# A change to a kernel

A Trainium2 kernel in Tile for eight cores. Each change is traced through the code before it is run; then its result is given, and at the end why.

## The inputs

From the reference program:

~~~python
D_MODEL = 1024
BATCH = 1
SEQ = 512
DEPTH = 2
N_MIXERS = 2
N_HEADS = 16
HEAD_DIM = D_MODEL // N_HEADS
ATTN_WIDTH = N_HEADS * HEAD_DIM
Q_BLOCK = 128
POOL_WINDOWS = (2, 4, 8, 16)
N_POOL_GROUPS = len(POOL_WINDOWS)
POOL_GROUP_DIM = D_MODEL // N_POOL_GROUPS
D_FF = ((8 * D_MODEL // 3 + 255) // 256) * 256
N_ATTN_LAYERS = (DEPTH + 1) // 2
N_POOL_LAYERS = DEPTH // 2
EPS = 1e-6
kernel_name = "stickbreak_pool_interleaved_trunk"
_drawn_inputs = setup_float32
def setup_float32(seed: int = 0) -> dict:
    key = jax.random.key(0)
    ks = jax.random.split(key, 12)
    f32 = jnp.float32
    x = jax.random.normal(ks[0], (BATCH, SEQ, D_MODEL), f32)
    mix_norm = 1.0 + 0.02 * jax.random.normal(ks[1], (DEPTH, D_MODEL), f32)
    ffn_norm = 1.0 + 0.02 * jax.random.normal(ks[2], (DEPTH, D_MODEL), f32)
    attn_w_qkv = jax.random.normal(ks[3], (N_ATTN_LAYERS, D_MODEL, 3 * ATTN_WIDTH), f32) * D_MODEL ** -0.5
    attn_q_norm = 1.0 + 0.02 * jax.random.normal(ks[4], (N_ATTN_LAYERS, HEAD_DIM), f32)
    attn_k_norm = 1.0 + 0.02 * jax.random.normal(ks[5], (N_ATTN_LAYERS, HEAD_DIM), f32)
    attn_w_o = jax.random.normal(ks[6], (N_ATTN_LAYERS, ATTN_WIDTH, D_MODEL), f32) * ATTN_WIDTH ** -0.5
    pool_w = jax.random.normal(ks[7], (N_POOL_LAYERS, N_POOL_GROUPS, POOL_GROUP_DIM, POOL_GROUP_DIM), f32) * POOL_GROUP_DIM ** -0.5
    pool_scale = 1.0 + 0.02 * jax.random.normal(ks[8], (N_POOL_LAYERS, D_MODEL), f32)
    ffn_w_gu = jax.random.normal(ks[9], (DEPTH, D_MODEL, 2 * D_FF), f32) * D_MODEL ** -0.5
    ffn_w_down = jax.random.normal(ks[10], (DEPTH, D_FF, D_MODEL), f32) * D_FF ** -0.5
    return {"x": x, "mix_norm": mix_norm, "ffn_norm": ffn_norm,
            "attn_w_qkv": attn_w_qkv, "attn_q_norm": attn_q_norm, "attn_k_norm": attn_k_norm,
            "attn_w_o": attn_w_o, "pool_w": pool_w, "pool_scale": pool_scale,
            "ffn_w_gu": ffn_w_gu, "ffn_w_down": ffn_w_down}
def setup_float32(seed=0):
    import zlib
    import numpy as np
    out = dict(_drawn_inputs(seed))
    spreads = {}
    factors = {'mix_norm': 2.856,
     'ffn_norm': 3.239,
     'attn_q_norm': 8.0,
     'attn_k_norm': 8.0,
     'pool_scale': 5.133}
    for name, (base, spread) in spreads.items():
        noise = np.random.default_rng([zlib.crc32(name.encode()), seed]).standard_normal(out[name].shape)
        drawn = base * np.exp(spread * noise) if base else spread * noise
        out[name] = __import__('jax').numpy.asarray(drawn.astype(out[name].dtype))
    for name, factor in factors.items():
        out[name] = (out[name] * factor).astype(out[name].dtype)
    return out
def setup_inputs():
    return {k: jnp.asarray(v).astype(jnp.bfloat16) for k, v in setup_float32(0).items()}
~~~

## The kernel

This version passes the check below. Parts that the changes do not touch are left out, as marked.

~~~python
import numpy as np
import ml_dtypes
from concourse import mybir, bass
BF = mybir.dt.bfloat16
F16 = mybir.dt.float16
F32 = mybir.dt.float32
ALU = mybir.AluOpType
AF = mybir.ActivationFunctionType
GROUPS = [list(range(8))]
P = 128
D = 1024
S = 512
NC_ = 8
H = 2
T = S // H
OWN = T // NC_
HALO = 16
NB = OWN // 16
PW = OWN + HALO
FF = 2816
FC = FF // NC_
FT = [(0, 128), (128, 128), (256, 96)]
EPS = 1e-6
I32 = mybir.dt.int32
RSQRT_MAGIC = 0x5F3759DF
RS_LEAD = -5.0 / 16.0
WINDOWS = (2, 4, 8, 16)
PIECES = [(i, i + 256) for i in range(0, D, 256)]
def input_shard_spec():
    core = ("core_a", "core_b", "hbm")
    return {
        "attn_w_o": (None, core, None),
        "ffn_w_down": (None, core, None),
    }
def _bf_consts():
    ident = np.eye(128, dtype=np.float32)
# ... lines 37 to 47 left out
def _core_tables():
    out = np.zeros((NC_, OWN, H * 4 * PW), np.float32)
    for c in range(NC_):
        for h in range(H):
            k = h * T + c * OWN + np.arange(OWN)
            t = h * T + c * OWN + np.arange(PW)
            for g, w in enumerate(WINDOWS):
                d = t[None, :] - k[:, None]
                m = ((d >= 0) & (d < w)) / np.minimum(t + 1, w)[None, :] - (d == 0)
                out[c, :, (h * 4 + g) * PW:(h * 4 + g + 1) * PW] = RS_LEAD * m
    return out.reshape(NC_ * OWN, -1)
def kernel(tc, ins, outs):
# ... lines 60 to 62 left out
    W = cst_np.shape[1]
    cst_d = nc.inline_tensor(cst_np.astype(ml_dtypes.bfloat16), name="cst_bf")
    tab_np = _core_tables()
    TW = tab_np.shape[1]
    tab_d = nc.inline_tensor(tab_np, name="core_tab")
    ENG = mybir.EngineType
# ... lines 69 to 73 left out
    ):
        x_sb = wk.tile([P, 4, D], BF, name="x_sb", tag="big")
        def load_x(eng, b):
            eng.dma_start(out=x_sb[:, b, :], in_=x[0, b * 128:(b + 1) * 128, :])
        wraw = wk.tile([P, 8, 384], BF, name="wraw", tag="big")
        wqkv = sb.tile([P, 8, 384], F16, name="wqkv")
        wsrc = ins["attn_w_qkv"][0].rearrange("(c p) e -> p c e", p=P)
        def load_w(i):
            nc.sync.dma_start(out=wraw[:, :, i * 128:(i + 1) * 128], in_=wsrc[:, :, bass.ds(pid * 128 + i * 1024, 128)])
        cst = sb.tile([P, W], BF, name="cst")
# ... lines 84 to 92 left out
        load_w(2)
        ident = cst[:, 0:128]
        upper = cst[:, 128:256]
        blk64 = cst[:, 256:384]
# ... lines 97 to 99 left out
        prm = sb.tile([44, P], BF, name="prm")
        mixn = sb.tile([16, P], BF, name="mixn")
        nc.scalar.dma_start(out=mixn[:], in_=ins["mix_norm"][:, :].rearrange("l (c p) -> (l c) p", p=P))
        for r, name in ((32, "attn_q_norm"), (33, "attn_k_norm")):
            nc.gpsimd.dma_start(out=prm[r:r + 1, :].rearrange("o (i d) -> o i d", i=2), in_=ins[name][:, :].unsqueeze(1).broadcast_to([1, 2, 64]))
        nc.gpsimd.dma_start(out=prm[16:32, :], in_=ins["ffn_norm"][:, :].rearrange("l (c p) -> (l c) p", p=P))
        nc.gpsimd.memset(prm[0:16, :], 0.0)
        nc.scalar.preload_act_table_set("natural_log_exp_and_others")
        xres = [sb.tile([OWN, D], BF, name=f"xres{h}") for h in range(H)]
        tab = sb.tile([OWN, TW], F32, name="tab")
        nc.sync.dma_start(out=tab[:], in_=tab_d[bass.ds(pid * OWN, OWN), :])
        wo = sb.tile([P, D], BF, name="wo")
# ... lines 112 to 114 left out
        wgu = [sb.tile([P, 8, 2 * FC], BF, name=f"wgu{l}") for l in range(2)]
        wdn = [sb.tile([P, 3, D], BF, name=f"wdn{l}") for l in range(2)]
        wp_raw = wk.tile([P, 8, 256], BF, name="wp_raw", tag="big")
        wp = sb.tile([P, 8, 256], F16, name="wp")
        psc = sb.tile([P, D], BF, name="psc")
        def ffn_pieces(l):
            src = ins["ffn_w_gu"][l].rearrange("(c p) f -> p c f", p=P)
            res = []
            for g in range(2):
                for q in range(2):
                    res.append((wgu[l][:, 4 * q:4 * q + 4, g * FC:(g + 1) * FC], src[:, 4 * q:4 * q + 4, bass.ds(pid * FC + g * FF, FC)]))
            res.append((wdn[l][:, 0:2, :], ins["ffn_w_down"][l, 0:256, :].rearrange("(k p) d -> p k d", p=P)))
            res.append((wdn[l][0:96, 2, :], ins["ffn_w_down"][l, 256:352, :]))
            return res
        for o, i_ in ffn_pieces(0):
            nc.sync.dma_start(out=o, in_=i_)
        nc.sync.dma_start(out=wp_raw[:], in_=ins["pool_w"][0].rearrange("g (k p) e -> p (g k) e", p=P))
        nc.sync.dma_start(out=psc[:], in_=ins["pool_scale"][:, :].broadcast_to([P, D]))
        later = ffn_pieces(1)
        def load_later(inst):
            o, i_ = later.pop(0)
            dma = nc.sync.dma_start(out=o, in_=i_)
            tc.add_manual_dep(dma.ins, inst.ins.name, mybir.DependencyInfo(mybir.DependencyClass.Sync, mybir.DependencyReason.DATA), reason="keep the queues free")
        ones = sb.tile([P, S], BF, name="ones")
        nc.vector.memset(ones[:], 1.0)
        oned = sb.tile([P, P], BF, name="oned")
        nc.vector.memset(oned[:], 1.0 / D)
        eps_hi = float(np.float32(EPS / P).astype(ml_dtypes.bfloat16))
        eps_lo = float(np.float32(EPS / P - eps_hi).astype(ml_dtypes.bfloat16))
        epst = [sb.tile([P, P], BF, name=f"epst{i}") for i in range(2)]
        for t, v in zip(epst, (eps_hi, eps_lo)):
            nc.vector.memset(t[:], v)
        xr_bank = [ps.tile([P, 512], F32, name=f"xr{h}") for h in range(H)]
        xr = [t[:, 0:8 * OWN].rearrange("p (c t) -> p c t", c=8) for t in xr_bank]
        def keep_clock(n, start=False):
            for i in range(2 * n):
                nc.tensor.matmul(xr_bank[1][:, 256:512], lhsT=ones[:, 0:128], rhs=ones[:, 0:256], start=start and i == 0, stop=True, skip_group_check=True)
        keep_clock(5, True)
        def rsqrt_act(out, in_, bias=0.0):
            nc.scalar.activation(out, in_, AF.Ln, bias=bias)
            return nc.scalar.activation(out, out, AF.Exp, scale=-0.5)
        ss = sb.tile([P, 4], F32, name="ss")
        xT = sb.tile([P, 8, S], BF, name="xT")
        def square(b):
            junk = wk.tile([P, D], BF, name="junk", bufs=1)
            nc.scalar.activation(junk[:], x_sb[:, b, :], AF.Square, accum_out=ss[:, b:b + 1])
        def turn(b):
            t_ps = ps.tile([P, 8, P], BF, name="t_ps", tag="mm", bufs=6)
            for c in range(8):
                nc.tensor.transpose(t_ps[:, c, :], x_sb[:, b, c * 128:(c + 1) * 128], ident)
            dst = xT[:, :, b * 128:(b + 1) * 128]
            nc.vector.tensor_copy(dst, t_ps[:])
        for b in range(2):
            square(b)
            turn(b)
        prm_ps = ps.tile([P, 64], BF, name="prm_ps", tag="mm", bufs=6)
        nc.tensor.transpose(prm_ps[:, 0:16], mixn[:], ident[0:16, 0:16])
        prc = sb.tile([P, 34], F32, name="prc")
        nc.vector.tensor_copy(prc[:, 0:16], prm_ps[:, 0:16])
        pid_t = nc.tensor.partition_id()
        gmix = [prc[:, 8 * l:8 * l + 8] for l in range(2)]
        gsc = sb.tile([P, 32], F32, name="gsc")
        gmix1s = gsc[:, 8:16]
        gffns = [gsc[:, 16 + 8 * l:24 + 8 * l] for l in range(2)]
        qg = prc[:, 32:33]
        kg = sb.tile([P, 2], F32, name="kg")
        nc.vector.memset(kg[:], 0.0)
        def scale_act(i, chunks):
            for c in chunks:
                cs = slice(i * 128, (i + 1) * 128)
                nc.scalar.activation(wqkv[:, c, cs], wraw[:, c, cs], AF.Copy, scale=gmix[0][:, c:c + 1])
        def scale_w(eng, i, chunks=range(8)):
            for c in chunks:
                cs = slice(i * 128, (i + 1) * 128)
                eng.tensor_scalar(wqkv[:, c, cs], wraw[:, c, cs], gmix[0][:, c:c + 1], None, op0=ALU.mult)
        ms = sb.tile([P, 4], F32, name="ms")
        rx = sb.tile([P, 4], F32, name="rx")
        epsb = sb.tile([P, 4, P], BF, name="epsb")
        qT = [sb.tile([P, 4, 64], F16, name=f"qT{h}") for h in range(H)]
        kT = [sb.tile([P, S], F16, name=f"kT{hd}") for hd in range(2)]
        sqk = wk.tile([P, S], BF, name="sqk", bufs=1)
        sqq = [wk.tile([P, T], BF, name="sqq") for h in range(H)]
        rk = wk.tile([P, S], F32, name="rk", bufs=1)
        rq = [wk.tile([P, T], F32, name="rq") for h in range(H)]
        pk = ps.tile([P, S], F32, name="pk", tag="mm", bufs=6)
        pqa = ps.tile([P, T], F32, name="pqa", tag="mm", bufs=6)
        pq = [pqa[:], xr_bank[1][:, 0:T]]
        xTh = xT.rearrange("p c (b h q) -> p c b h q", b=4, h=2)
        def proj_k(lo, hi, cs=range(8)):
            for c in cs:
                nc.tensor.matmul(pk[:, lo:hi], lhsT=wqkv[:, c, 128:256], rhs=xT[:, c, lo:hi], start=c == 0 and lo == 0, stop=c == 7, skip_group_check=True)
        def proj_q(h, cs):
            for c in cs:
                nc.tensor.matmul(pq[h], lhsT=wqkv[:, c, 0:128], rhs=xTh[:, c, :, h, :], start=c == 0, stop=c == 7, skip_group_check=True)
        def mean_eps(pm, w, o):
            for b in range(4):
                nc.tensor.matmul(pm[:, b * w:(b + 1) * w], lhsT=epsb[:, b, :], rhs=ident[:, o:o + w], start=b == 0, stop=False, skip_group_check=True)
        def mean_sq(pm, sq):
            nc.tensor.matmul(pm[:], lhsT=blk64, rhs=sq[:], start=False, stop=True, skip_group_check=True)
        scale_w(nc.vector, 1, range(0, 5))
# ... lines 215 to 227 left out
        for hd in range(2):
            r = slice(64 * hd, 64 * hd + 64)
            nc.vector.tensor_scalar(kg[r, hd:hd + 1], prc[r, 33:34], 0.125, None, op0=ALU.mult)
        nc.vector.tensor_scalar(epsb[:], ms[:].unsqueeze(2).broadcast_to([P, 4, P]), EPS, None, op0=ALU.mult)
        scale_w(nc.vector, 0, range(3, 8))
        scale_act(0, range(3))
        nc.scalar.activation(sqk[:], pk[:], AF.Square)
        rsqrt_act(rx[:], ms[:])
        scale_w(nc.gpsimd, 2)
        nc.gpsimd.tensor_scalar(gsc[:], prc[:, 0:32], RS_LEAD, None, op0=ALU.mult)
        pmk = ps.tile([P, S], F32, name="pmk", tag="mm", bufs=6)
        proj_q(0, range(0, 3))
# ... lines 240 to 243 left out
        nc.scalar.activation(sqq[0][:], pq[0], AF.Square)
        nc.scalar.activation(rk[:], rk[:], AF.Exp, scale=-0.5)
        pmq = ps.tile([P, T], F32, name="pmq", tag="mm", bufs=6)
        mean_eps(pmq, 64, 0)
# ... lines 248 to 252 left out
        def put_q(h):
            nc.vector.scalar_tensor_tensor(qT[h].rearrange("p b q -> p (b q)"), pq[h], qg, rq[h][:], op0=ALU.mult, op1=ALU.mult)
        def put_k(hd):
            nc.vector.scalar_tensor_tensor(kT[hd][:], pk[:], kg[:, hd:hd + 1], rk[:], op0=ALU.mult, op1=ALU.mult)
        put_k(0)
        put_q(0)
        put_k(1)
        raw = sb.tile([P, T], F32, name="qraw")
        nc.vector.tensor_copy(raw[:], pq[1])
        pq[1] = raw[:]
        def q_b():
            pmq = ps.tile([P, T], F32, name="pmq", tag="mm", bufs=6)
            mean_eps(pmq, 64, 64)
            mean_sq(pmq, sqq[1])
            return pmq
        def proj_v():
            pv = ps.tile([P, 4, 128], F32, name="pv", tag="mm", bufs=6)
            for b in range(4):
                for c in range(8):
                    nc.tensor.matmul(pv[:, b, :], lhsT=xT[:, c, b * 128:(b + 1) * 128], rhs=wqkv[:, c, 256:384],
                                     start=b == 0 and c == 0, stop=b == 3 and c == 7, skip_group_check=True)
            return pv
        v_sb = sb.tile([P, 4, 128], BF, name="v_sb")
        def evac_v(pv):
            for b in range(4):
                nc.vector.tensor_scalar(v_sb[:, b, :], pv[:, b, :], rx[:, b:b + 1], None, op0=ALU.mult)
        recv = [[sb.tile([P, NB, D], BF, name=f"recv{e}{h}") for h in range(H)] for e in range(3)]
        hall = [[sb.tile([P, 2, NC_, 4, OWN], BF, name=f"hall{e}{h}") for h in range(H)] for e in range(2)]
        rall = [[sb.tile([P, NC_, OWN], F32, name=f"rall{e}{h}") for h in range(H)] for e in range(2)]
        pall = [sb.tile([P, 1 + NC_, 8, HALO], BF, name=f"pall{h}") for h in range(H)]
        nc.vector.memset(pall[0][:, 0], 0.0)
        oall = [sb.tile([P, 2, D], BF, name=f"oall{h}") for h in range(H)]
        shared = [t[:] for e in recv for t in e] + [t[:] for e in hall + rall for t in e] + [t[:] for t in oall] + [t[:, 1:] for t in pall]
        with tc.collective(replica_groups=GROUPS, shared_outs=shared, sems=23 * H) as cc:
            sem = iter(cc.sems)
            def exchange(out, in_, **kw):
                s = next(sem)
                inc = cc.remote_dma_broadcast_einops(out, in_, remote_sem=s, **kw)
                cc.wait_inc(s, inc, acquire=[out])
            clock = [0.0]
            arrival = {}
            def scatter(e, h, b, src, lo=0, hi=D):
                exchange(recv[e][h][:, b, lo:hi], src[:, lo:hi], rearrange="R (S j) c -> S (R j) c", sizes=dict(S=8))
                arrival[e, h, b] = clock[0] + 2.2 + 0.55 * (hi - lo) / D
            def evac(i, out, in_):
                if i % 2 == 0:
                    nc.vector.tensor_copy(out, in_)
                else:
                    nc.scalar.activation(out, in_, AF.Copy)
            def block_cols(t, k, rows, b):
                return t[0:rows, k, 128 * b:128 * b + 128]
            OFF = [0, 256, 448, 576]
            NQ = [256, 192, 128, 64]
            def mask(t, h):
                for o, st in ((0, 256), (448, 128)):
                    v = t[:, o:o + 64 + st].rearrange("p (i q) -> p i q", q=64)[:, ::st // 64, :]
                    nc.vector.tensor_tensor(v, v, msk[h].unsqueeze(1).broadcast_to([P, 2, 64]), op=ALU.mult)
            class Att:
                pass
            def att_z(h):
                t = Att()
                t.a = wk.tile([P, 2, 640], BF, name="a_sb")
                t.sp = wk.tile([P, 2, 640], BF, name="sp")
                t.z = []
                for hd in range(2):
                    z0 = ps.tile([P, 448], F32, name="z0", tag="mm", bufs=6)
                    z1 = ps.tile([P, 192], F32, name="z1", tag="mm", bufs=6)
                    t.z.append((z0[:], z1[:]))
                    for i in range(4):
                        zt, o = (z0, OFF[i]) if i < 2 else (z1, OFF[i] - 448)
                        nc.tensor.matmul(zt[:, o:o + NQ[i]], lhsT=kT[hd][:, i * 128:(i + 1) * 128], rhs=qT[h][:, i:4, :],
                                         start=i % 2 == 0, stop=i % 2 == 1, skip_group_check=True)
                return t
            def att_sp(t, h, hd, masked=True):
                for zt, o, w in ((t.z[hd][0], 0, 448), (t.z[hd][1], 448, 192)):
                    nc.scalar.activation(t.sp[:, hd, o:o + w], zt, AF.Softplus)
                if masked:
                    mask(t.sp[:, hd], h)
            def att_spn(t, hd):
                for zt in t.z[hd]:
                    nc.scalar.activation(zt, zt, AF.Softplus, scale=-1.0)
            def exp_table():
                nc.scalar.preload_act_table_set("natural_log_exp_and_others")
            def att_tail(t, hd):
                for i in range(4):
                    zt, o = (t.z[hd][0], OFF[i]) if i < 2 else (t.z[hd][1], OFF[i] - 448)
                    nc.tensor.matmul(zt[:, o:o + NQ[i]], lhsT=upper, rhs=t.sp[:, hd, OFF[i]:OFF[i] + NQ[i]],
                                     start=False, stop=i == 3, skip_group_check=True)
                    for k in range(i + 1, 4):
                        nc.tensor.matmul(zt[:, o + NQ[i] - NQ[k]:o + NQ[i]], lhsT=ones[:, 0:128], rhs=t.sp[:, hd, OFF[k]:OFF[k] + NQ[k]],
                                         start=False, stop=k == 3, skip_group_check=True)
            def att_exp(t, h, hd):
                nc.scalar.activation(t.a[:, hd, 0:448], t.z[hd][0], AF.Exp, scale=-1.0)
                nc.scalar.activation(t.a[:, hd, 448:640], t.z[hd][1], AF.Exp, scale=-1.0)
                mask(t.a[:, hd], h)
            def att_av(t, h):
                po = ps.tile([P, 256], F32, name="po", tag="mm", bufs=6)
                for hd in range(2):
                    for i in range(4):
                        nc.tensor.matmul(po[64 * hd:64 * hd + 64, 256 - NQ[i]:256], lhsT=v_sb[:, i, 64 * hd:64 * hd + 64],
                                         rhs=t.a[:, hd, OFF[i]:OFF[i] + NQ[i]], start=i == 0, stop=i == 3, skip_group_check=True)
                ot = sb.tile([P, 1, T], BF, name=f"oT{h}")
                pov = po.rearrange("p (k s b j) -> p b s j k", k=4, s=8, b=2)
                for b in range(NB):
                    dst = block_cols(ot, 0, P, b).rearrange("p (s j k) -> p s j k", s=8, j=4)
                    nc.vector.tensor_copy(dst, pov[:, b])
                return ot
            def attn_out(h, ot, b, engs, split=False):
                part = wk.tile([P, D], BF, name="part", bufs=4)
                for c in range(2):
                    cs = slice(c * 512, (c + 1) * 512)
                    pd = ps.tile([P, 512], F32, name="pd", tag="mm", bufs=6)
                    nc.tensor.matmul(pd[:], lhsT=block_cols(ot, 0, P, b), rhs=wo[:, cs], start=True, stop=True)
                    evac(engs[c], part[:, cs], pd[:])
                    if split:
                        scatter(0, h, b, part, cs.start, cs.stop)
                if not split:
                    scatter(0, h, b, part)
            def start_residual(h):
                for c in range(8):
                    nc.tensor.matmul(xr[h][:, c, :], lhsT=xres[h][:, c * 128:(c + 1) * 128], rhs=ident[0:OWN, 0:OWN],
                                     start=c == 0, stop=False, skip_group_check=True)
            def fold(e, h, b):
                for c in range(8):
                    nc.tensor.matmul(xr[h][:, c, 16 * b:16 * b + 16], lhsT=recv[e][h][:, b, c * 128:(c + 1) * 128], rhs=sel,
                                     start=False, stop=False, skip_group_check=True)
            def mean_square(h, sq, w, slot):
                pm = xr_bank[h][:, 8 * OWN + slot:8 * OWN + slot + w]
                for t in epst:
                    nc.tensor.matmul(pm, lhsT=t[:], rhs=ones[:, 0:w], start=False, stop=False, skip_group_check=True)
                for c in range(8):
                    nc.tensor.matmul(pm, lhsT=oned[:], rhs=sq[:, c, :], start=False, stop=c == 7, skip_group_check=True)
                return pm
            def rsqrt_dve(y, pm, fill=()):
                rows, w = y.shape
                t, e_ = (wk.tile([rows, w], F32, name=f"{n}{w}") for n in ("t", "e"))
                fill = list(fill)
                steps = [
                    lambda: nc.vector.tensor_scalar(y[:].bitcast(I32), pm.bitcast(I32), -0.5, RSQRT_MAGIC, op0=ALU.mult, op1=ALU.add),
                ]
                if w == 1:
                    steps.append(lambda: nc.vector.tensor_scalar(e_[:], y[:], y[:], pm, op0=ALU.mult, op1=ALU.mult))
                else:
                    steps.append(lambda: nc.vector.tensor_tensor(t[:], y[:], y[:], op=ALU.mult))
                    steps.append(lambda: nc.vector.tensor_tensor(e_[:], t[:], pm, op=ALU.mult))
                steps += [
                    lambda: nc.vector.scalar_tensor_tensor(t[:], e_[:], -4.2, e_[:], op0=ALU.add, op1=ALU.mult),
                    lambda: nc.vector.scalar_tensor_tensor(t[:], t[:], 7.0, e_[:], op0=ALU.add, op1=ALU.mult),
                    lambda: nc.vector.scalar_tensor_tensor(y[:], t[:], -7.0, y[:], op0=ALU.add, op1=ALU.mult),
                ]
                for f in steps:
                    f()
                    g = fill.pop(0) if fill else None
                    if g:
                        g()
            def gather(e, h):
                xg = sb.tile([P, 8, OWN], BF, name=f"xg{e}{h}")
                for k in range(2):
                    ks = slice(4 * k, 4 * k + 4)
                    nc.vector.tensor_tensor(xg[:, ks], xr[h][:, ks], gffns[e][:, ks].unsqueeze(2).broadcast_to([P, 4, OWN]), op=ALU.mult)
                    exchange(hall[e][h][:, k], xg[:, ks], repeat="R p c t -> S p R c t")
                sq = wk.tile([P, 8, OWN], BF, name="sq")
                nc.scalar.activation(sq[:], xr[h][:], AF.Square)
                return sq
            def gather_rms(e, h, sq):
                pm = mean_square(h, sq, OWN, e * OWN)
                r = sb.tile([P, OWN], F32, name=f"rms{e}{h}")
                rsqrt_dve(r, pm)
                clock[0] += 0.2
                yield clock[0] + 1.5
                exchange(rall[e][h][:], r[:], repeat="R p t -> S p R t")
            def ffn(l, h, then):
                act = sb.tile([P, 3, T], BF, name=f"act{l}{h}")
                rt = rall[l][h].rearrange("p s t -> p (s t)")
                late = []
                inst = [None]
                def gate_up(dst, m, g, k, start, stop):
                    f0, fn = FT[m]
                    for c in range(4):
                        inst[0] = nc.tensor.matmul(dst[0:fn], lhsT=wgu[l][:, 4 * k + c, g * FC + f0:g * FC + f0 + fn], rhs=hall[l][h][:, k, :, c, :],
                                                   start=start and c == 0, stop=stop and c == 3, skip_group_check=True)
                        if c % 2:
                            yield 0.265
                            run_late()
                def load(unit):
                    for _ in range({(0, 1): (1, 2, 3, 3), (1, 0): (3, 5)}.get((l, h), ()).count(unit)):
                        load_later(inst[0])
                def gate(src, fn):
                    gr = wk.tile([P, T], F32, name="gr")
                    si = wk.tile([P, T], BF, name="si")
                    nc.vector.tensor_tensor(gr[0:fn], src[0:fn], rt[0:fn], op=ALU.mult)
                    nc.scalar.activation(si[0:fn], gr[0:fn], AF.Silu)
                    return si
                def up(src, fn):
                    ur = wk.tile([P, T], BF, name="ur")
                    nc.vector.tensor_tensor(ur[0:fn], src[0:fn], rt[0:fn], op=ALU.mult)
                    return ur
                def product(m, si, ur):
                    fn = FT[m][1]
                    sv, uv = (t.rearrange("p (s b j) -> p b s j", s=8, b=NB) for t in (si, ur))
                    for b in range(NB):
                        dst = block_cols(act, m, fn, b).rearrange("p (s j) -> p s j", s=8)
                        nc.vector.tensor_tensor(dst, sv[0:fn, b], uv[0:fn, b], op=ALU.mult)
                def run_late(force=False):
                    for e in late:
                        e[0] -= 1
                    while late and (force or late[0][0] <= 0):
                        late.pop(0)[1]()
                for m in range(2):
                    pg = ps.tile([P, 2, T], F32, name="pg", tag="mm", bufs=6)
                    for k in range(2):
                        for g in range(2):
                            yield from gate_up(pg[:, g, :], m, g, k, start=g == 0 and k == 0, stop=g == 1 and k == 1)
                            load(2 * k + g + 4 * m)
                    si = gate(pg[:, 0, :], FT[m][1])
                    ur = up(pg[:, 1, :], FT[m][1])
                    late.append([4, lambda m=m, si=si, ur=ur: product(m, si, ur)])
                m, fn = 2, FT[2][1]
                halves = []
                for g in range(2):
                    pg = ps.tile([P, T], F32, name="pg1", tag="mm", bufs=6)
                    for k in range(2):
                        yield from gate_up(pg, m, g, k, start=k == 0, stop=k == 1)
                    halves.append((gate, up)[g](pg, fn))
                run_late(True)
                product(m, *halves)
                def down(pd, b, lo, hi, ms_):
                    for m in ms_:
                        fn = FT[m][1]
                        nc.tensor.matmul(pd[:, 0:hi - lo], lhsT=block_cols(act, m, fn, b), rhs=wdn[l][0:fn, m, lo:hi], start=m == 0, stop=m == 2)
                    return 0.263 * len(ms_) * (hi - lo) / 512
                def new_pd():
                    return ps.tile([P, 512], F32, name="pd", tag="mm", bufs=6)
                halves_c = ((0, 512), (512, 1024))
                if l == 0 or h == 0:
                    for b in range(NB):
                        part = wk.tile([P, D], BF, name="part", bufs=4)
                        pds = [new_pd(), new_pd()]
                        last = b == NB - 1
                        if not last:
                            for (lo, hi), pd in zip(halves_c, pds):
                                yield down(pd, b, lo, hi, (0, 1))
                        for (lo, hi), pd in zip(halves_c, pds):
                            yield down(pd, b, lo, hi, (0, 1, 2) if last else (2,))
                            evac(1, part[:, lo:hi], pd[:])
                            if last:
                                scatter(l + 1, h, b, part, lo, hi)
                        if not last:
                            scatter(l + 1, h, b, part)
                            arrival[l + 1, h, b] += 0.45
                        if b == 0:
                            launch(then)
                else:
                    launch(then)
                    pds = {}
                    for ps_, ms_ in (((0, 1), (0, 1)), ((0,), (2,)), ((1,), (2,)), ((2,), (0, 1, 2)), ((3,), (0, 1, 2))):
                        for i in ps_:
                            lo, hi = PIECES[i]
                            for b in range(NB):
                                if ms_[0] == 0:
                                    pds[i, b] = new_pd()
                                yield down(pds[i, b], b, lo, hi, ms_)
                                if ms_[-1] == 2:
                                    part = wk.tile([P, 256], BF, name="parth", bufs=8)
                                    evac(b + 1, part[:], pds[i, b][:, 0:hi - lo])
                                    exchange(recv[2][h][:, b, lo:hi], part[:], rearrange="R (S j) c -> S (R j) c", sizes=dict(S=8))
                                    arrival[2, h, b, i] = clock[0] + 2.2
            def after_attention(h):
                for b in range(NB):
                    yield arrival[0, h, b]
                    fold(0, h, b)
                    clock[0] += 0.2
                yield clock[0] + 0.25
                sq = gather(0, h)
                yield clock[0] + 1.1
                yield from gather_rms(0, h, sq)
            x3b = sb.tile([P, 8, OWN], BF, name="x3b")
            def pool_layer(h):
                sq = wk.tile([P, 8, OWN], BF, name="sqp")
                xg = wk.tile([P, 8, OWN], BF, name="xgp")
                for b in range(NB):
                    yield arrival[1, h, b]
                    cs = slice(16 * b, 16 * b + 16)
                    fold(1, h, b)
                    nc.scalar.activation(sq[:, :, cs], xr[h][:, :, cs], AF.Square)
                    nc.vector.tensor_tensor(xg[:, :, cs], xr[h][:, :, cs], gmix[1].unsqueeze(2).broadcast_to([P, 8, 16]), op=ALU.mult)
                    clock[0] += 0.2
                yield clock[0] + 0.5
                pm = xr_bank[1 - h][0:OWN, 10 * OWN:10 * OWN + 1]
                for t in epst:
                    nc.tensor.matmul(pm, lhsT=t[:, 0:OWN], rhs=ones[:, 0:1], start=False, stop=False, skip_group_check=True)
                for c in range(8):
                    nc.tensor.matmul(pm, lhsT=sq[:, c, :], rhs=oned[:, 0:1], start=False, stop=c == 7, skip_group_check=True)
                xt = wk.tile([OWN, 8, P], BF, name="xt")
                xt_ps = [ps.tile([OWN, 4, P], BF, name="xt_ps", tag="mm", bufs=6) for _ in range(2)]
                for c in range(8):
                    nc.tensor.transpose(xt_ps[c // 4][:, c % 4, :], xg[:, c, :], ident)
                nc.scalar.copy(xt[:, 0:4, :], xt_ps[0][:])
                r = wk.tile([OWN, 1], F32, name="rp")
                rsqrt_dve(r, pm, [None] * 2 + [lambda k=k: nc.vector.tensor_copy(xt[:, 4 + 2 * k:6 + 2 * k, :], xt_ps[1][:, 2 * k:2 * k + 2, :]) for k in range(2)])
                mix = wk.tile([OWN, 4, PW], BF, name="mix")
                nc.vector.tensor_scalar(mix.rearrange("p g t -> p (g t)"), tab[:, h * 4 * PW:(h + 1) * 4 * PW], r[:], None, op0=ALU.mult)
                clock[0] += 0.8
                yield clock[0] + 1.1
                pp_ps = ps.tile([P, 8, PW], F32, name="pp_ps", tag="mm", bufs=6)
                for c in range(8):
                    nc.tensor.matmul(pp_ps[:, c, :], lhsT=xt[:, c, :], rhs=mix[:, c // 2, :], start=c == 0, stop=c == 7, skip_group_check=True)
                pn = sb.tile([P, 8, HALO], BF, name=f"pn{h}")
                nc.scalar.copy(pn[:], pp_ps[:, :, OWN:])
                exchange(pall[h][:, 1:], pn[:], repeat="R p c t -> S p R c t")
                pp = wk.tile([P, 8, OWN], BF, name="pp")
                nc.scalar.copy(pp[:], pp_ps[:, :, 0:OWN])
                clock[0] += 0.3
                come = clock[0] + 2.8
                yield clock[0] + 0.85
                def project(out, src):
                    for g in range(4):
                        for ec in range(2):
                            for k in range(2):
                                nc.tensor.matmul(out[:, 2 * g + ec], lhsT=wp[:, 2 * g + k, ec * 128:(ec + 1) * 128], rhs=src(2 * g + k),
                                                 start=False, stop=False, skip_group_check=True)
# ... lines 574 to 586 left out
            def finish_rows():
# ... lines 588 to 593 left out
                xo = wk.tile([P, 8, OWN], BF, name="xo")
                nc.scalar.copy(xo[:], xr[0][:])
                yield clock[0] + 0.75
                ot = sb.tile([OWN, 8, P], BF, name="ofin0")
                for k in range(2):
                    pf = ps.tile([OWN, 4, P], BF, name="pf", tag="mm", bufs=6)
# ... lines 600 to 605 left out
            def finish(h):
                yield clock[0] + 1.0
                ot = sb.tile([OWN, D], BF, name=f"ofin{h}")
# ... lines 609 to 647 left out
            def step(ch):
                if not isinstance(ch, list):
                    ch = next(c for c in chains if c[1] is ch)
                clock[0] = max(clock[0], ch[0])
                try:
                    ch[0] = next(ch[1])
                except StopIteration:
                    chains.remove(ch)
            def poll():
                while any(ch[0] <= clock[0] for ch in chains):
                    step(min((ch for ch in chains if ch[0] <= clock[0]), key=lambda ch: ch[0]))
            def launch(gen):
                chains.append([clock[0], gen])
            def drain(gen):
                while any(ch[1] is gen for ch in chains):
                    step(min(chains, key=lambda c: c[0]))
            def run(l, h, then):
                for dur in ffn(l, h, then):
                    clock[0] += dur
                    poll()
# ... lines 668 to 723 left out
~~~

## The check

Each version is built for the chip and then run in the instruction-level simulator with its race detector on. The run must end, and the outputs must be finite and agree with the reference within bounds. A version can fail by a data race, a semaphore race, a deadlock, NaN or inf, wrong values, a read of memory that it has not written, or a refusal by the build. The simulator fills memory that was never written with NaN and refuses most reads of bytes that still belong to an earlier tile. Tile gives a tile its slot at its first write; tiles of one tag take their slots in the order in which the code first writes them, while other ready work may be reordered; a deadlock over slots is found when the kernel is built. The race detector takes semaphore waits and drains, with what follows from them, as order. Queue order serves between TensorE's matmuls and transposes, except in the row-tile case below; on another engine it does not order a compute instruction's write after an earlier compute instruction's read, whatever the distance. It also counts as data races, when nothing orders them, two engines on one PSUM bank and 32-partition quadrant, reads included; two matmuls from different row tiles of one tiling mode into one bank and quadrant; and two Pool instructions in which different Q7 cores both read or both write the same 16 partitions, the cores being counted from each operand's start partition. A wait on an engine's compute instruction covers its earlier compute instructions. Most reads of SBUF or PSUM bytes last written under another tensor's name are refused, padding included.

## Change 1, to the kernel above

~~~diff
--- before.py
+++ after.py
@@ -137,6 +137,8 @@
             tc.add_manual_dep(dma.ins, inst.ins.name, mybir.DependencyInfo(mybir.DependencyClass.Sync, mybir.DependencyReason.DATA), reason="keep the queues free")
         ones = sb.tile([P, S], BF, name="ones")
         nc.vector.memset(ones[:], 1.0)
+        onef = sb.tile([1, 1], F32, name="onef")
+        nc.vector.memset(onef[:], 1.0)
         oned = sb.tile([P, P], BF, name="oned")
         nc.vector.memset(oned[:], 1.0 / D)
         eps_hi = float(np.float32(EPS / P).astype(ml_dtypes.bfloat16))
@@ -458,28 +460,58 @@
                         e[0] -= 1
                     while late and (force or late[0][0] <= 0):
                         late.pop(0)[1]()
-                for m in range(2):
-                    pg = ps.tile([P, 2, T], F32, name="pg", tag="mm", bufs=6)
-                    for k in range(2):
-                        for g in range(2):
-                            yield from gate_up(pg[:, g, :], m, g, k, start=g == 0 and k == 0, stop=g == 1 and k == 1)
-                            load(2 * k + g + 4 * m)
-                    si = gate(pg[:, 0, :], FT[m][1])
-                    ur = up(pg[:, 1, :], FT[m][1])
-                    late.append([4, lambda m=m, si=si, ur=ur: product(m, si, ur)])
-                m, fn = 2, FT[2][1]
+                pg = ps.tile([P, 2, T], F32, name="pg", tag="mm", bufs=6)
+                for k in range(2):
+                    for g in range(2):
+                        yield from gate_up(pg[:, g, :], 0, g, k, start=g == 0 and k == 0, stop=g == 1 and k == 1)
+                        load(2 * k + g)
+                si = gate(pg[:, 0, :], FT[0][1])
+                ur = up(pg[:, 1, :], FT[0][1])
+                late.append([4, lambda si=si, ur=ur: product(0, si, ur)])
+                f0, fn = FT[2]
+                pt = ps.tile([P, 512], F32, name="pt", tag="mm", bufs=6)
+                rc = wk.tile([P, NB], F32, name="rc")
+                w3 = wgu[l].rearrange("p c (g f) -> p c g f", g=2)[:, :, :, f0:f0 + fn]
+                pr = []
+                for b in range(NB):
+                    bs = slice(16 * b, 16 * b + 16)
+                    o = 2 * fn * b
+                    for c in range(8):
+                        inst[0] = nc.tensor.matmul(pt[:, o:o + 2 * fn], lhsT=hall[l][h][:, c // 4, :, c % 4, bs], rhs=w3[:, c],
+                                                   start=b == 0 and c == 0, stop=c == 7, skip_group_check=True)
+                        if c % 2:
+                            yield 0.2
+                            run_late()
+                    if b == 0:
+                        for i in range(NB):
+                            nc.tensor.matmul(pt[:, 4 * fn + i:4 * fn + i + 1], lhsT=rall[l][h][0:1, :, 16 * i:16 * i + 16], rhs=onef[:],
+                                             start=False, stop=True, skip_group_check=True)
+                        nc.vector.tensor_copy(rc[:], pt[:, 4 * fn:4 * fn + NB])
+                    load(4 + b)
+                    st = wk.tile([P, fn], BF, name="st")
+                    p_ = wk.tile([P, fn], BF, name="pr")
+                    nc.scalar.activation(st[:], pt[:, o:o + fn], AF.Silu, scale=rc[:, b:b + 1])
+                    nc.vector.scalar_tensor_tensor(p_[:], pt[:, o + fn:o + 2 * fn], rc[:, b:b + 1], st[:], op0=ALU.mult, op1=ALU.mult)
+                    pr.append(p_)
+                def turn_product():
+                    pa = ps.tile([P, NB, P], BF, name="pa", tag="mm", bufs=6)
+                    for b in range(NB):
+                        nc.tensor.transpose(pa[0:fn, b, :], pr[b][:], ident)
+                    nc.vector.tensor_copy(act[0:fn, 2, :], pa[0:fn].rearrange("p b t -> p (b t)"))
+                late.append([6, turn_product])
                 halves = []
                 for g in range(2):
                     pg = ps.tile([P, T], F32, name="pg1", tag="mm", bufs=6)
                     for k in range(2):
-                        yield from gate_up(pg, m, g, k, start=k == 0, stop=k == 1)
-                    halves.append((gate, up)[g](pg, fn))
+                        yield from gate_up(pg, 1, g, k, start=k == 0, stop=k == 1)
+                        load(6 + 2 * g + k)
+                    halves.append((gate, up)[g](pg, FT[1][1]))
                 run_late(True)
-                product(m, *halves)
+                product(1, *halves)
                 def down(pd, b, lo, hi, ms_):
                     for m in ms_:
                         fn = FT[m][1]
-                        nc.tensor.matmul(pd[:, 0:hi - lo], lhsT=block_cols(act, m, fn, b), rhs=wdn[l][0:fn, m, lo:hi], start=m == 0, stop=m == 2)
+                        nc.tensor.matmul(pd[:, 0:hi - lo], lhsT=block_cols(act, m, fn, b), rhs=wdn[l][0:fn, m, lo:hi], start=m == 0, stop=m == 1)
                     return 0.263 * len(ms_) * (hi - lo) / 512
                 def new_pd():
                     return ps.tile([P, 512], F32, name="pd", tag="mm", bufs=6)
@@ -491,9 +523,9 @@
                         last = b == NB - 1
                         if not last:
                             for (lo, hi), pd in zip(halves_c, pds):
-                                yield down(pd, b, lo, hi, (0, 1))
+                                yield down(pd, b, lo, hi, (0, 2))
                         for (lo, hi), pd in zip(halves_c, pds):
-                            yield down(pd, b, lo, hi, (0, 1, 2) if last else (2,))
+                            yield down(pd, b, lo, hi, (0, 2, 1) if last else (1,))
                             evac(1, part[:, lo:hi], pd[:])
                             if last:
                                 scatter(l + 1, h, b, part, lo, hi)
@@ -505,14 +537,14 @@
                 else:
                     launch(then)
                     pds = {}
-                    for ps_, ms_ in (((0, 1), (0, 1)), ((0,), (2,)), ((1,), (2,)), ((2,), (0, 1, 2)), ((3,), (0, 1, 2))):
+                    for ps_, ms_ in (((0, 1), (0, 2)), ((0,), (1,)), ((1,), (1,)), ((2,), (0, 2, 1)), ((3,), (0, 2, 1))):
                         for i in ps_:
                             lo, hi = PIECES[i]
                             for b in range(NB):
                                 if ms_[0] == 0:
                                     pds[i, b] = new_pd()
                                 yield down(pds[i, b], b, lo, hi, ms_)
-                                if ms_[-1] == 2:
+                                if ms_[-1] == 1:
                                     part = wk.tile([P, 256], BF, name="parth", bufs=8)
                                     evac(b + 1, part[:], pds[i, b][:, 0:hi - lo])
                                     exchange(recv[2][h][:, b, lo:hi], part[:], rearrange="R (S j) c -> S (R j) c", sizes=dict(S=8))
~~~

### Trace

1. The diff, hunk by hunk.
 - Setup: a new tile `onef` [1,1] F32, set to 1.0 on VectorE.
 - `ffn`, first part: block m=0 stays. Block m=2 becomes token-major in `pt` (one bank, tag "mm"), with `rc`, `st` and `pr` in `wk`, and `turn_product` with PSUM tile `pa`. Block m=1 moves last, as `pg1` halves. The `load` unit numbers change.
 - `down`: `stop=m == 2` becomes `stop=m == 1`.
 - First `down` loop: (0,1)/(2,) becomes (0,2)/(1,), and (0,1,2) becomes (0,2,1).
 - Second `down` loop: the same reordering, with the finish test now `ms_[-1] == 1`.

2. `pt` columns. fn = 96 and NB = 2. For b=0, o = 0 and columns 0:192 are written; for b=1, o = 192 and columns 192:384. The rms columns are 384 and 385. The tile has 512 F32 columns, 2 KiB, so everything fits one bank without overlap.

3. Matmul shapes. `hall[l][h][:, c // 4, :, c % 4, bs]` is [128, 8, 16], giving M = 128 tokens in (s, j) order. `hall` is [P,2,NC_,4,OWN], and chunk c = 4k + c' matches `wgu[l][:, 4 * k + c, ...]` of `gate_up`. `w3[:, c]` is [128, 2, 96], N = 192, gate columns 256:352 and then FC+256:FC+352, which are the f0 = 256 slices. A flat output against a split moving operand already occurs in `proj_q`. A split stationary operand is new; an operand is a start address with several step/count pairs after the partition, so the form is encodable.

4. Does the flag pattern keep the sums? At b=0, c=0 `start` clears the bank's bits on all four quadrants and overwrites columns 0:192. Trips c=1..7 add. The rms matmuls have start=False on columns whose bits are clear, so they overwrite. At b=1, c=0 there is start=False on clear columns 192:384, an overwrite, then seven adds. No second start follows in that bank. This is the Trainium skill's PSUM idiom: one `first_mm`, later groups on disjoint columns.

5. Rms matmul. lhsT is `rall[l][h][0:1, :, 16*i:16*i+16]`, F32 [1,8,16]; rhs is `onef` F32 [1,1]. The result is [128,1] holding r of token (s, 16i+j), the same token order as step 3. `r` is computed alike on every partition because `oned` and `epst` broadcast over output partitions, so partition 0 suffices. F32 passes into a clear column overwrite first and then accumulate.

6. Could K=1 beside K=128 be a row-tile race in bank `pt`? The two K=1 matmuls use the same row position, partition 0. The K=128 ones use the full array, which is another tiling mode, and the check counts different row tiles of one mode. `start_residual` (K=32) followed by `fold` (K=128) into `xr[h]` already makes this mixture. No race arises here.

7. Is `rall` there when TensorE reads it? The retained `gate(pg[:, 0, :], ...)` reads `rt`, the same bytes, earlier in the trace, so the `exchange` with `acquire=[out]` precedes. The tracked write makes TensorE wait too. `onef` is written at setup.

8. Two engines on bank `pt`. The order in the code for b=0 is matmuls, rms matmuls, `tensor_copy(rc)`, Silu, `scalar_tensor_tensor`; then the b=1 matmuls into the same bank. Tile serializes same-bank accesses by two engines within one tensor, so b=1 waits for b=0's readers. Silu needs `rc` and the multiply needs `st`, so ScalarE and VectorE also follow each other through data. It costs time and leaves no unordered pair.

9. Operand legality. Silu has an F32 pointer scale of [128,1], in `rc`. `scalar_tensor_tensor` has one PSUM tensor input, one SBUF tensor and an SBUF scalar, all starting at partition 0. Output is bf16 in SBUF. Values: silu(r·gate) times r·up equals the old `product`, including the RS_LEAD factor carried in `gffns`.

10. `turn_product`. `pr[b]` is [128 tokens, 96]; `ident` is 128 by 128; output `pa[0:96, b, :]` is bf16 like its input, unit step, even count. The copy reads only the 96 written partitions into `act[0:96, 2, :]`, 256 columns as b·128 + (s·16 + j), exactly what `block_cols(act, 2, 96, b)` reads. The closure's `fn` stays 96: `gate_up` and `down` bind their own `fn`, and the halves use `FT[1][1]`.

11. Late list by hand. `product(0)` enters with 4; the token-major block calls `run_late` 8 times, so it runs at the fourth call, during b=0. `turn_product` enters with 6; the `pg1` loops make 2 calls × 4 = 8, so it fires at the sixth, in g=1. `run_late(True)` would force any rest, and `product(1, *halves)` follows. All three m of `act` are traced before `down`.

12. Slots. `pr` needs two live `wk` buffers, and that pool's default count is two. `si`/`ur` of m=0 are consumed before those of m=1 are written. On "mm": one tile is live per phase (`pg`, then `pt`, then `pg1`), and `pa` is momentarily second beside `pg1`. `pa` is evacuated in the same call. The old `down` kept two or more open across yields, so the peak is not pushed up here. SBUF grows by well under 2 KiB.

13. `load` units. They now run 0..3, 4, 5, then 6..9. For (0,1), units 1,2,3,3 fire four times; for (1,0), units 3 and 5 fire, 5 after b=1. Six pops match the six pieces. `wdn[1]` is issued before the first `down` of (1,0), and its dependency points at an earlier matmul, so there is no cycle.

14. `down` reorder. Main loop, b=0: (0,2) starts at m=0 and (1,) stops. b=1: (0,2,1). In the other loop, pieces 0 and 1 open with (0,2), where `ms_[-1]` is 2 and nothing is evacuated, then (1,) evacuates; pieces 2 and 3 open and finish in one trip. `ms_[0] == 0` still creates each `pd` exactly once.

15. Traced clock. The middle block yields 8 × 0.2 in place of 8 × 0.265, so other chains may interleave slightly differently. The number and owners of `exchange` calls are unchanged, and each takes its own semaphore. The driver's ordering lines are left out and not guessed at.

16. Weighing. No step found a fault. The riskiest new access is the write of `pt` by b=1 and by the K=1 F32 matmuls in a bank that other engines read; step 8's same-bank serialization and step 4's single `start` close it. Residual risk lies in builder acceptance of the split stationary operand. The forecast is a pass.

Verdict before the run: it passes the check (chance of passing: 83 in 100).

### Result

The version was refused by the build.

~~~text
AssertionError: matmul: the stationary operand (lhsT) lowers to [[2048, 128], [128, 8], [1, 16]], which must be a [K, M] pattern with exactly one free dimension (got 3 dims including the partition dim); slice or rearrange lhsT so its free dims merge (the compiler back end: "RHS AP can only have one free dimension")
~~~

## Trying a fix

Step 3 let the split stationary operand through; the build refuses it. In `lhsT=hall[l][h][:, c // 4, :, c % 4, bs]`, 2048 and 128 are the partition step and count. [128, 8] walks the senders (4 chunks of OWN = 32 apart), and [1, 16] takes half of each sender's 32 tokens, so the steps do not merge. The rms `lhsT` has the same slip: [32, 8] and [1, 16]. The change brought both in. A repair that keeps M = 128 needs 128 tokens at one step. Packing `hall` chunk by chunk in (sender, token) order gives 256 adjacent tokens; `rt` already has that order. A block is then four senders, so the copy after the transposes must restore (half, sender, j) for `act`. A local pack leaves the collectives' layout alone.

~~~diff
--- before.py
+++ after.py
@@ -473,10 +473,14 @@
                 rc = wk.tile([P, NB], F32, name="rc")
                 w3 = wgu[l].rearrange("p c (g f) -> p c g f", g=2)[:, :, :, f0:f0 + fn]
+                hp = wk.tile([P, 8, T], BF, name="hp", tag="big")
+                hpv = hp.rearrange("p c (s t) -> p c s t", s=NC_)
+                for k in range(2):
+                    nc.vector.tensor_copy(hpv[:, 4 * k:4 * k + 4], hall[l][h][:, k].rearrange("p s c t -> p c s t"))
                 pr = []
                 for b in range(NB):
-                    bs = slice(16 * b, 16 * b + 16)
+                    bs = slice(128 * b, 128 * b + 128)
                     o = 2 * fn * b
                     for c in range(8):
-                        inst[0] = nc.tensor.matmul(pt[:, o:o + 2 * fn], lhsT=hall[l][h][:, c // 4, :, c % 4, bs], rhs=w3[:, c],
+                        inst[0] = nc.tensor.matmul(pt[:, o:o + 2 * fn], lhsT=hp[:, c, bs], rhs=w3[:, c],
                                                    start=b == 0 and c == 0, stop=c == 7, skip_group_check=True)
                         if c % 2:
@@ -485,5 +489,5 @@
                     if b == 0:
                         for i in range(NB):
-                            nc.tensor.matmul(pt[:, 4 * fn + i:4 * fn + i + 1], lhsT=rall[l][h][0:1, :, 16 * i:16 * i + 16], rhs=onef[:],
+                            nc.tensor.matmul(pt[:, 4 * fn + i:4 * fn + i + 1], lhsT=rt[0:1, 128 * i:128 * i + 128], rhs=onef[:],
                                              start=False, stop=True, skip_group_check=True)
                         nc.vector.tensor_copy(rc[:], pt[:, 4 * fn:4 * fn + NB])
@@ -495,8 +499,11 @@
                     pr.append(p_)
                 def turn_product():
-                    pa = ps.tile([P, NB, P], BF, name="pa", tag="mm", bufs=6)
+                    pa = ps.tile([P, T], BF, name="pa", tag="mm", bufs=6)
                     for b in range(NB):
-                        nc.tensor.transpose(pa[0:fn, b, :], pr[b][:], ident)
-                    nc.vector.tensor_copy(act[0:fn, 2, :], pa[0:fn].rearrange("p b t -> p (b t)"))
+                        nc.tensor.transpose(pa[0:fn, b * 128:(b + 1) * 128], pr[b][:], ident)
+                    pav = pa.rearrange("p (s b j) -> p b s j", s=8, b=NB)
+                    for b in range(NB):
+                        dst = block_cols(act, 2, fn, b).rearrange("p (s j) -> p s j", s=8)
+                        nc.vector.tensor_copy(dst, pav[0:fn, b])
                 late.append([6, turn_product])
                 halves = []
~~~

Both stationary operands now have one free dimension of 128 elements, and data, rms and `act` agree on token order. `hp` takes 4 KiB inside the 8 KiB slots of tag "big", so SBUF does not grow; `wraw` is dead by then, but left-out lines decide when `wp_raw` is. The refusal may have hidden another fault, most likely around the F32 matmul with K = 1 and N = 1 or the slots. A pass is more likely than not. Chance of passing: 70 in 100.

The patched version passed the check.

The run confirms that the packed `hp` and flat `rt` slices build, and that the token order in `act` agrees with the reference; the patched version was not run on a chip. The patch cures the fault. It gives up the direct read of `hall`: the token-major matmuls now wait for two VectorE copies per `ffn` call. The rms hunk was not tested alone, so the run does not prove that it was needed.

## Why change 1 failed

The deciding rule is the build's own: a stationary operand may have one free dimension, so its step/count pairs have to merge, the outer step being the inner count times the inner step. Here the merge would need a sender step of 16, and the layout of `hall` fixes it at 128. Before the change the exchanged data entered these matmuls as `rhs`, with weight slices adjacent in the row as `lhsT`.

On a chip. The build refuses this version, so no program exists and nothing reaches a chip.

The trace in hindsight. Step 3 noted that "A split stationary operand is new" and then closed it with "the form is encodable". Its precedent, `proj_q`, splits the moving operand `rhs`, so it says nothing about `lhsT`. Step 16 named the builder's acceptance as residual risk but gave it little weight.

Step 5 passed `rall[l][h][0:1, :, 16*i:16*i+16]` without forming its steps; 32 against 16·1 shows that it does not merge either. No run shows the builder's answer to that operand alone.

The printed kernel gave a hint, though not the rule. Its printed `lhsT` operands lower to one free dimension. `att_av` rearranges while evacuating `po`, and `product` writes in the order that `block_cols` reads, so that later stationary slices are 128 adjacent columns. Among the printed matmul operands that TensorE reads, split patterns such as `xTh[:, c, :, h, :]` appear only as `rhs`. The patched version follows the same habit: it rearranges in a copy and slices adjacent columns afterwards.

To carry over. When a change makes a multi-dim slice the stationary operand of a matmul, write out its step/count pairs and check that the free dims merge into one (outer step = inner count × inner step). A split `rhs` elsewhere is no precedent for `lhsT`.
